# A change to a kernel

A Trainium2 kernel in Tile. Each change is traced through the code before it is run; then its result is given, and at the end why.

## The inputs

From the reference program:

~~~python
D_MODEL = 1024
BATCH = 1
SEQ = 256
DEPTH = 2
MEM_LEN = 256
EPS = 1e-6
D_FF = 2816
CONV_WIDTH = 3
CONV_CH = D_MODEL // 2
SWA_HEADS = 8
SWA_KV_HEADS = 2
SWA_HEAD_DIM = 64
WINDOW = 128
MOBA_HEADS = 8
MOBA_KV_HEADS = 4
MOBA_HEAD_DIM = D_MODEL // MOBA_HEADS
MOBA_BLOCK = 256
MOBA_TOPK = 3
MOBA_Q_CHUNK = 16
REL_BUCKETS = 32
REL_MAX_DIST = 128
REL_HEADS = SWA_HEADS
XA_HEADS = 4
XA_HEAD_DIM = 128
XA_W = XA_HEADS * XA_HEAD_DIM
N_EVEN = (DEPTH + 1) // 2
N_ODD = DEPTH // 2
SWA_Q_W = SWA_HEADS * SWA_HEAD_DIM
SWA_KV_W = SWA_KV_HEADS * SWA_HEAD_DIM
EVEN_IN = 3 * CONV_CH + SWA_Q_W + 2 * SWA_KV_W
EVEN_MIX = CONV_CH + SWA_Q_W
MOBA_Q_W = MOBA_HEADS * MOBA_HEAD_DIM
MOBA_KV_W = MOBA_KV_HEADS * MOBA_HEAD_DIM
ODD_IN = MOBA_Q_W + 2 * MOBA_KV_W
kernel_name = 'hybrid_shortconv_swa_moba_macaron'
_drawn_inputs = setup_inputs
def setup_inputs(seed: int = 0) -> dict:
    key = jax.random.key(seed)
    ks = jax.random.split(key, 32)
    f32 = jnp.float32
    def w(k, shape, fan_in):
        return jax.random.normal(k, shape, f32) * fan_in ** -0.5
    def gain(k, shape):
        return 1.0 + 0.02 * jax.random.normal(k, shape, f32)
    return {
        'x': jax.random.normal(ks[0], (BATCH, SEQ, D_MODEL), f32),
        'mem': jax.random.normal(ks[1], (BATCH, MEM_LEN, D_MODEL), f32),
        'ffn1_norm': gain(ks[2], (DEPTH, D_MODEL)),
        'ffn1_w_gate': w(ks[3], (DEPTH, D_MODEL, D_FF), D_MODEL),
        'ffn1_w_up': w(ks[4], (DEPTH, D_MODEL, D_FF), D_MODEL),
        'ffn1_w_down': w(ks[5], (DEPTH, D_FF, D_MODEL), D_FF),
        'mix_norm': gain(ks[6], (DEPTH, D_MODEL)),
        'ev_w_in': w(ks[7], (N_EVEN, D_MODEL, EVEN_IN), D_MODEL),
        'ev_conv_w': w(ks[8], (N_EVEN, CONV_WIDTH, CONV_CH), CONV_WIDTH),
        'ev_sinks': 0.5 * jax.random.normal(ks[9], (N_EVEN, SWA_HEADS), f32),
        'ev_w_out': w(ks[10], (N_EVEN, EVEN_MIX, D_MODEL), EVEN_MIX),
        'od_w_in': w(ks[11], (N_ODD, D_MODEL, ODD_IN), D_MODEL),
        'od_w_out': w(ks[12], (N_ODD, MOBA_Q_W, D_MODEL), MOBA_Q_W),
        'rel_bias': 0.2 * jax.random.normal(ks[13], (REL_BUCKETS, REL_HEADS), f32),
        'xa_norm': gain(ks[14], (DEPTH, D_MODEL)),
        'xa_w_q': w(ks[15], (DEPTH, D_MODEL, XA_W), D_MODEL),
        'xa_w_kv': w(ks[16], (DEPTH, D_MODEL, 2 * XA_W), D_MODEL),
        'xa_w_o': w(ks[17], (DEPTH, XA_W, D_MODEL), XA_W),
        'mem_norm': gain(ks[18], (D_MODEL,)),
        'ffn2_norm': gain(ks[19], (DEPTH, D_MODEL)),
        'ffn2_w_gate': w(ks[20], (DEPTH, D_MODEL, D_FF), D_MODEL),
        'ffn2_w_up': w(ks[21], (DEPTH, D_MODEL, D_FF), D_MODEL),
        'ffn2_w_down': w(ks[22], (DEPTH, D_FF, D_MODEL), D_FF),
        'final_norm': gain(ks[23], (D_MODEL,)),
    }
def setup_inputs(seed=0):
    import zlib
    import numpy as np
    out = dict(_drawn_inputs(seed))
    spreads = {}
    factors = {'ffn1_norm': 4.157,
     'ev_sinks': 5.402,
     'xa_norm': 8.0,
     'mem_norm': 8.0,
     'ffn2_norm': 6.158,
     'final_norm': 2.901}
    for name, (base, spread) in spreads.items():
        noise = np.random.default_rng([zlib.crc32(name.encode()), seed]).standard_normal(out[name].shape)
        drawn = base * np.exp(spread * noise) if base else spread * noise
        out[name] = __import__('jax').numpy.asarray(drawn.astype(out[name].dtype))
    for name, factor in factors.items():
        out[name] = (out[name] * factor).astype(out[name].dtype)
    return out
~~~

## The kernel

This version passes the check below.

~~~python
import heapq
import math
from collections import deque
from contextlib import ExitStack
from itertools import chain
import numpy as np
import concourse.bacc as bacc
import concourse.bass as bass
import concourse.tile as tile
from concourse import mybir
from concourse.bass_utils import run_bass_kernel_spmd
from concourse.masks import make_identity
F32 = mybir.dt.float32
F32R = mybir.dt.float32r
AF = mybir.ActivationFunctionType
ALU = mybir.AluOpType
AX = mybir.AxisListType
PSUM = bass.MemoryType.PSUM
DRAM = bass.MemoryType.DRAM
P = 128
D = 1024
KT = D // P
S = 256
FF = 2816
FT = FF // P
DEPTH = 2
EPS = 1e-6
NEG = -1e30
BUCKETS = 32
MAX_DIST = 128
WINDOW = 128
XA, EARLY_XA, EARLY_OD = 3, 3, 5
WARM = 9
BLK = 8
CHUNK = 16
NTILES = 4 * (2 * KT * FT + FT * KT) + KT * 18 + KT * KT + KT * 16 + KT * KT + 2 * (KT * 12 + 4 * KT)
NORMS = ["ffn1_norm", "mix_norm", "xa_norm", "ffn2_norm"]
VCOL = {(n, l): (i * DEPTH + l) * KT for i, n in enumerate(NORMS) for l in range(DEPTH)}
VCOL["mem_norm"] = len(NORMS) * DEPTH * KT
VCOL["conv"] = VCOL["mem_norm"] + KT
NVEC = VCOL["conv"] + 3 * 4
class Stream:
    AHEAD_BLOCKS = 4
    AHEAD_CHUNKS = 3
    BUFS = 5
    def __init__(self, nc, pool, src):
        self.nc, self.pool, self.src = nc, pool, src
        self.order = []
        self.raw, self.split = {}, {}
        self.n_loaded = self.n_split = 0
        self.due = deque()
        self.n_due = 0
        self.fine = False
    def load(self, cuts=(0, CHUNK)):
        c = self.n_loaded
        t = self.raw[c] = self.pool.tile([P, CHUNK * P], F32, name="raw", bufs=4)
        self.n_loaded += 1
        for i, j in zip(cuts, cuts[1:]):
            self.nc.sync.dma_start(t[:, i * P:j * P], self.src[c][:, i * P:j * P])
            yield
    def _load_to(self, n):
        while self.n_loaded < min(n, NTILES // CHUNK):
            for _ in self.load():
                pass
    def _due_to(self, n):
        while self.n_due < min(n, NTILES // BLK):
            self.due.append(self.n_due)
            self.n_due += 1
    def fill(self, cuts=None):
        if not self.due:
            return
        cuts = cuts or ((0, BLK // 2, BLK) if self.fine else (0, BLK))
        b = self.due.popleft()
        c, o = divmod(b * BLK, CHUNK)
        self._load_to(c + 1)
        raw = self.raw[c][:, o * P:(o + BLK) * P]
        hi = self.pool.tile([P, BLK * P], F32R, name="whi", bufs=self.BUFS)
        lo = self.pool.tile([P, BLK * P], F32R, name="wlo", bufs=self.BUFS)
        for i, j in zip(cuts, cuts[1:]):
            at = slice(i * P, j * P)
            self.nc.scalar.activation(hi[:, at], raw[:, at], AF.Copy)
            self.nc.vector.tensor_tensor(lo[:, at], raw[:, at], hi[:, at].bitcast(F32), op=ALU.subtract)
        self.split[b] = (hi, lo)
        self.split.pop(b - self.BUFS, None)
        self.n_split = b + 1
    def flush(self):
        while self.due:
            self.fill()
    def take(self, name, layer, row, col, n=1):
        i = len(self.order)
        for k in range(n):
            self.order.append((name, layer, row, col + k * P, 1) if n == 1 else
                              (name, layer, row, col + k % 2 * 2 * P + k // 2, 2))
        b, o = divmod(i, BLK)
        assert o + n <= BLK and n in (1, 4)
        self._load_to(b * BLK // CHUNK + 1 + self.AHEAD_CHUNKS)
        self._due_to(b + 1 + self.AHEAD_BLOCKS)
        while self.n_split <= b:
            self.fill()
        hi, lo = self.split[b]
        return hi[:, o * P:(o + n) * P], lo[:, o * P:(o + n) * P]
class Order:
    def __init__(self):
        self.t = 0.0
        self.tasks = []
        self.n = 0
    def after(self, delay, fn, cost):
        heapq.heappush(self.tasks, (self.t + delay, self.n, fn, cost))
        self.n += 1
    def run(self, fillers):
        fillers = deque(fillers)
        while self.tasks or fillers:
            if self.tasks and self.tasks[0][0] <= self.t:
                self._task()
                continue
            ready = fillers[0][0]() if fillers else math.inf
            if ready <= self.t or (fillers and not self.tasks):
                _, fn, cost = fillers.popleft()
                self.t = max(self.t, ready if ready < math.inf else self.t)
                self.t += cost
                fn()
            elif self.tasks and self.tasks[0][0] <= ready:
                self.t = self.tasks[0][0]
                self._task()
            else:
                self.t = ready
    def _task(self):
        _, _, fn, cost = heapq.heappop(self.tasks)
        self.t += cost
        fn()
def always():
    return 0.0
def paired(t):
    return t.rearrange("p (b a) -> p a b", b=2)
def halves(t):
    return t.rearrange("p (b a) -> p b a", b=2)
def unpaired(ps):
    return ps.rearrange("p (a b) -> p b a", b=2)
class Split:
    def __init__(self, t):
        v = t.rearrange("p (b m a) -> p b m a", b=2, m=2)
        self.v, self.hi, self.lo = v, v[:, :, 0], v[:, :, 1]
        self.both = paired(t)
        self.high, self.low = self.both[:, :P], self.both[:, P:]
def build(nc, tc, ctx, a):
    consts = ctx.enter_context(tc.tile_pool(name="consts", bufs=1))
    wpool = ctx.enter_context(tc.tile_pool(name="wpool", bufs=1))
    act = ctx.enter_context(tc.tile_pool(name="act", bufs=1))
    psum = ctx.enter_context(tc.tile_pool(name="psum", bufs=1, space=PSUM))
    dram = ctx.enter_context(tc.tile_pool(name="dram", bufs=1, space=DRAM))
    def acc_tile():
        return psum.tile([P, 512], F32, name="acc", bufs=4)
    def sc_tile():
        return psum.tile([P, 512], F32, name="sc", bufs=2)
    def tr_tile():
        return psum.tile([P, 512], F32, name="tr", bufs=2)
    def w1():
        return act.tile([P, S], F32, name="w1", bufs=8)
    def w2():
        return act.tile([P, 512], F32, name="w2", bufs=6)
    x = consts.tile([P, KT, S], F32, name="x")
    vecs = consts.tile([P, NVEC], F32, name="vecs")
    ws = Stream(nc, wpool, a["w"])
    nc.scalar.dma_start(vecs, a["vecs"])
    pieces = chain(ws.load((0, 3, 9, CHUNK)), ws.load((0, 8, CHUNK)))
    for k, n in ((0, 1), (1, 1), (2, 2), (4, 2), (6, 2)):
        nc.sync.dma_start(x[:, k:k + n], a["xT"][:, k:k + n])
        next(pieces)
    ws._load_to(ws.AHEAD_CHUNKS)
    ident = consts.tile([P, P], F32, name="ident")
    make_identity(nc, ident)
    ones = consts.tile([P, 1], F32, name="ones")
    nc.gpsimd.memset(ones, 1.0)
    mhalf = consts.tile([P, 2], F32, name="mhalf")
    nc.gpsimd.memset(mhalf, -0.5)
    warm = act.tile([P, 2], F32, name="ms", bufs=2)
    nc.scalar.activation(warm, mhalf, AF.Silu)
    pt = tr_tile()
    for _ in range(WARM):
        nc.tensor.matmul(pt[:, :P], ident, ident, start=True, stop=True)
    pe = Order()
    def col(key, k):
        c = VCOL[key] + k
        return vecs[:, c:c + 1]
    class Normed:
        pass
    def new_normed(key, name, n_bufs, keep=False):
        n = Normed()
        n.key = key
        n.x = [None] * KT
        n.name, n.n_bufs = name, n_bufs
        n.acc = None
        n.ready = False
        n.waiting = []
        n.keep = keep
        return n
    def normed_tile(n, k, src):
        g = col(n.key, k)
        n.x[k] = x2 = Split(act.tile([P, 2 * S], F32R, name=n.name, bufs=n.n_bufs))
        nc.scalar.activation(x2.hi, halves(src), AF.Copy, scale=g)
        nc.vector.scalar_tensor_tensor(x2.lo, halves(src), g, x2.hi.bitcast(F32), op0=ALU.mult, op1=ALU.subtract)
        if not n.ready:
            squares(n, k, src)
    def squares(n, k, src):
        if k == 0:
            n.acc = act.tile([P, S], F32, name="sqacc", bufs=2)
            nc.gpsimd.tensor_tensor(n.acc, src, src, op=ALU.mult)
            return
        sq = act.tile([P, S], F32, name="sq", bufs=2)
        if k < KT - 1:
            nc.gpsimd.tensor_tensor(sq, src, src, op=ALU.mult)
            nc.gpsimd.tensor_tensor(n.acc, n.acc, sq, op=ALU.add)
        else:
            nc.scalar.activation(sq, src, AF.Square)
            nc.vector.tensor_tensor(n.acc, n.acc, sq, op=ALU.add)
    def norm_scale(n, delay=2300):
        def sums():
            pt = tr_tile()
            for t in range(2):
                nc.tensor.matmul(pt[:, t:t + 1], n.acc[:, t * P:(t + 1) * P], ones, start=True, stop=True)
            ms = act.tile([P, 2], F32, name="ms", bufs=2)
            nc.vector.tensor_scalar(ms, pt[:, :2], 1.0 / D, EPS, op0=ALU.mult, op1=ALU.add)
            n.rcol = act.tile([P, 2], F32, name="rcolm" if n.keep else "rcol", bufs=1 if n.keep else 2)
            nc.gpsimd.tensor_tensor(n.rcol, ms, mhalf, op=ALU.pow)
            pe.after(1700, spread, 120)
        def spread():
            pt = tr_tile()
            for t in range(2):
                nc.tensor.transpose(pt[:, t * P:(t + 1) * P], n.rcol[:, t:t + 1].to_broadcast([P, P]), ident)
            n.rbc = act.tile([P, S], F32, name="rbcm" if n.keep else "rbc", bufs=1 if n.keep else 2)
            nc.scalar.activation(n.rbc, pt[:, :S], AF.Copy)
            n.ready = True
            ws.fine = False
            for fn in n.waiting:
                fn()
            n.waiting = []
        pe.after(delay, sums, 250)
    def when_scaled(n, fn):
        if n.ready:
            fn()
        else:
            n.waiting.append(fn)
    def mm(ps, w, x2, start, stop):
        nc.tensor.matmul(ps, w[0], x2.both, start=start, stop=False)
        nc.tensor.matmul(ps[:, :S], w[1], x2.high, start=False, stop=stop)
    def mm_narrow(ps, w, x2, start, stop):
        nc.tensor.matmul(ps[:, :S], w[0], x2.high, start=start, stop=False)
        nc.tensor.matmul(ps[:, :S], w[0], x2.low, start=False, stop=False)
        nc.tensor.matmul(ps[:, :S], w[1], x2.high, start=False, stop=stop)
    def join(out, ps):
        nc.scalar.activation(halves(out), unpaired(ps[:, S:]), AF.Copy)
        nc.vector.tensor_tensor(halves(out), unpaired(ps[:, :S]), halves(out), op=ALU.add)
        return out
    def group(name, layer, c, n, evac):
        cell = []
        def part(ks):
            def go():
                if ks[0] == 0:
                    cell.append(acc_tile())
                ps = cell[0]
                for k in ks:
                    mm_narrow(ps, ws.take(name, layer, k * P, c), n.x[k], k == 0, k == KT - 1)
                if ks[-1] == KT - 1:
                    src = unpaired(ps[:, :S])
                    if not n.ready:
                        src = halves(w1())
                        nc.scalar.activation(src, unpaired(ps[:, :S]), AF.Copy)
                    when_scaled(n, lambda: evac(src))
            return always, go, len(ks) * 327
        return [part(range(4)), part(range(4, 8))]
    def group_tok(name, layer, c, n, evac):
        ps = []
        def part(ks):
            def go():
                if ks[0] == 0:
                    ps.extend(acc_tile() for _ in range(2))
                for k in ks:
                    wh, wl = (paired(w) for w in ws.take(name, layer, k * P, c, 4))
                    for t in range(2):
                        xh, xl = (n.x[k].v[:, t, h] for h in range(2))
                        nc.tensor.matmul(ps[t], xh, wh, start=k == 0, stop=False)
                        nc.tensor.matmul(ps[t], xh, wl, start=False, stop=False)
                        nc.tensor.matmul(ps[t], xl, wh, start=False, stop=k == KT - 1)
                if ks[-1] == KT - 1:
                    when_scaled(n, lambda: evac(ps))
            return always, go, len(ks) * 1300
        return [part(range(k, k + 2)) for k in range(0, KT, 2)]
    def add_to_x(j, part, nxt):
        nc.vector.tensor_tensor(halves(x[:, j]), part, halves(x[:, j]), op=ALU.add)
        normed_tile(nxt, j, x[:, j])
    def split_tile(src):
        x2 = Split(act.tile([P, 2 * S], F32R, name="h", bufs=FT))
        nc.scalar.activation(x2.hi, halves(src), AF.Copy)
        nc.vector.tensor_tensor(x2.lo, halves(src), x2.hi.bitcast(F32), op=ALU.subtract)
        return x2
    def to_tokens(out):
        def go():
            for u in range(2):
                for c in range(2):
                    pt = tr_tile()
                    for k in range(4):
                        nc.tensor.transpose(pt[:, k * P:(k + 1) * P], x[:, 4 * c + k, u * P:(u + 1) * P], ident)
                    nc.scalar.activation(out[:, u, c * 512:(c + 1) * 512], pt, AF.Copy)
        return go
    def ffn(which, layer, n, nxt, first=False, last=False):
        h = [None] * FT
        cur = {}
        def gates():
            for f in range(3):
                cur[f, 0] = acc_tile()
            for k in range(KT):
                for f in range(3):
                    w = ws.take(f"{which}_w_gate", layer, k * P, f * P)
                    mm(cur[f, 0], w, n.x[k], k == 0, k == KT - 1)
            for f in range(3):
                cur[f, 0] = join(w1(), cur[f, 0])
        def gate_up(f, part, ks):
            def go():
                if ks[0] == 0:
                    cur[f, part] = acc_tile()
                ps = cur[f, part]
                w = f"{which}_w_{'up' if part else 'gate'}"
                for k in ks:
                    mm(ps, ws.take(w, layer, k * P, f * P), n.x[k], k == 0, k == KT - 1)
                if ks[-1] == KT - 1:
                    cur[f, part] = join(w1(), ps)
                    if part == 1:
                        when_scaled(n, lambda: evac(f, cur[f, 0], cur[f, 1]))
            return always, go, len(ks) * 327
        def evac(f, g, u):
            nc.vector.tensor_tensor(g, g, n.rbc, op=ALU.mult)
            nc.scalar.activation(g, g, AF.Silu)
            ws.fill()
            nc.vector.tensor_tensor(u, g, u, op=ALU.mult)
            ws.fill()
            h[f] = split_tile(u)
            ws.flush()
        def down(j):
            def go():
                ps = acc_tile()
                ws.fine = j == KT - 1
                for k in range(FT):
                    w = ws.take(f"{which}_w_down", layer, k * P, j * P)
                    (mm_narrow if ws.fine else mm)(ps, w, h[k], k == 0, k == FT - 1)
                t = w1()
                part = unpaired(ps[:, :S]) if ws.fine else halves(join(t, ps))
                nc.vector.scalar_tensor_tensor(halves(t), part, 0.5, halves(n.rbc), op0=ALU.mult, op1=ALU.mult)
                add_to_x(j, halves(t), nxt)
                ws.flush()
            return always, go, FT * 327
        def down_tok():
            late = 2 * (ws.BUFS - 1)
            half_r = act.tile([P, 2], F32, name="half_r", bufs=1)
            pe.after(30000, lambda: nc.vector.tensor_scalar(half_r, n.rcol, 0.5, None, op0=ALU.mult), 0)
            pss, got, mean = {}, {}, [EPS, EPS]
            def part(fs, *regions):
                c = regions[0][1] // 512
                def go():
                    for f in fs:
                        if (f, c) not in got:
                            got[f, c] = ws.take(f"{which}_w_down", layer, f * P, c * 512, 4)
                        for reg in regions:
                            u, c0, c1 = reg
                            if f == 0:
                                pss[reg] = (sc_tile if c == 1 and c1 - c0 == 512 else acc_tile)()[:, :c1 - c0]
                            ps = pss[reg]
                            wh, wl = (paired(w)[:, (c0 - c * 512) // 2:(c1 - c * 512) // 2] for w in got[f, c])
                            hh, hl = (h[f].v[:, u, m] for m in range(2))
                            nc.tensor.matmul(ps, hh, wh, start=f == 0, stop=False)
                            nc.tensor.matmul(ps, hh, wl, start=False, stop=False)
                            nc.tensor.matmul(ps, hl, wh, start=False, stop=f == FT - 1)
                    if fs[-1] == FT - 1:
                        for u, c0, c1 in regions:
                            evac_tok(u, slice(c0, c1), pss[u, c0, c1])
                return always, go, sum(len(fs) * (c1 - c0) * 654 // 512 for _, c0, c1 in regions)
            def evac_tok(u, at, ps):
                y = xtok[:, u, at]
                nc.vector.scalar_tensor_tensor(y, ps, half_r[:, u:u + 1], y, op0=ALU.mult, op1=ALU.add)
                ss = act.tile([P, 1], F32, name="ss", bufs=2)
                nc.scalar.activation(w2()[:, :at.stop - at.start], y, AF.Square, accum_out=ss)
                ms = act.tile([P, 1], F32, name="mean", bufs=4)
                nc.vector.tensor_scalar(ms, ss, 1.0 / D, mean[u], op0=ALU.mult, op1=ALU.add)
                mean[u] = ms
                if at.stop < D:
                    nc.gpsimd.tensor_tensor(y, y, gfin[:, at], op=ALU.mult)
                    return
                r = act.tile([P, 1], F32, name="rcol", bufs=2)
                nc.gpsimd.tensor_tensor(r, ms, mhalf[:, 0:1], op=ALU.pow)
                out = a["out"][u * P:(u + 1) * P]
                nc.scalar.activation(xtok[:, u, :512], xtok[:, u, :512], AF.Copy, scale=r)
                nc.scalar.dma_start(out[:, :512], xtok[:, u, :512])
                nc.vector.scalar_tensor_tensor(y, y, r, gfin[:, at], op0=ALU.mult, op1=ALU.mult)
                if at.start > 512:
                    y = xtok[:, u, 512:at.start]
                    nc.vector.tensor_scalar(y, y, r, None, op0=ALU.mult)
                nc.sync.dma_start(out[:, 512:], xtok[:, u, 512:])
            end = range(FT - late, FT)
            right = ((0, 512, D), (1, 512, 768), (1, 768, D))
            return [part(range(i, i + 2), (0, 0, 512), (1, 0, 512)) for i in range(0, FT, 2)] + [
                part(range(FT - late), *right)] + [part(end, reg) for reg in right]
        norm_scale(n)
        parts = (range(4), range(4, KT))
        ups = [(always, gates, 3 * KT * 327)] if first else []
        ups += [gate_up(f, part, ks) for f in range(FT) for part in range(2) for ks in parts
                if not (first and part == 0 and f < 3)]
        if last:
            xtok = act.tile([P, 2, D], F32, name="bias", bufs=1)
            gfin = act.tile([P, D], F32, name="kT", bufs=2)
            src = a["final_norm"]
            nc.sync.dma_start(gfin, bass.AP(tensor=src.tensor, offset=src.offset, ap=[[0, P], [1, D]]))
            pe.after(20000, to_tokens(xtok), 2000)
        pe.run(ups + (down_tok() if last else [down(j) for j in range(KT)]))
    def softmax(ps, spans, bias, sink):
        pr = w2()
        m = act.tile([P, 2], F32, name="m", bufs=4)
        neg = act.tile([P, 2], F32, name="neg", bufs=4)
        den = act.tile([P, 2], F32, name="den", bufs=4)
        inv = act.tile([P, 2], F32, name="inv", bufs=4)
        if bias is None:
            nc.vector.tensor_reduce(neg, ps.rearrange("p (t k) -> p t k", t=2), axis=AX.X, op=ALU.max, negate=True)
            src = ps
        else:
            for t, (a0, a1) in enumerate(spans):
                nc.vector.tensor_tensor_reduce(pr[:, a0:a1], ps[:, a0:a1], bias[:, 0 if t else P:], 1.0,
                                               NEG if sink is None else sink, ALU.add, ALU.max, m[:, t:t + 1])
            nc.vector.tensor_scalar(neg, m, -1.0, None, op0=ALU.mult)
            src = pr
        for t, (a0, a1) in enumerate(spans):
            nc.scalar.activation(pr[:, a0:a1], src[:, a0:a1], AF.Exp, bias=neg[:, t:t + 1], accum_out=den[:, t:t + 1])
        if sink is not None:
            es = act.tile([P, 2], F32, name="es", bufs=4)
            nc.scalar.activation(es, neg, AF.Exp, bias=sink)
            ws.fill()
            nc.vector.tensor_tensor(den, den, es, op=ALU.add)
        else:
            ws.fill()
        nc.vector.reciprocal(inv, den)
        for t, (a0, a1) in enumerate(spans):
            nc.vector.tensor_scalar(pr[:, a0:a1], pr[:, a0:a1], inv[:, t:t + 1], None, op0=ALU.mult)
        return pr
    CAUSAL = ((0, P), (P, 3 * P))
    FULL = ((0, S), (S, 2 * S))
    def scores(q, k, causal):
        ps = sc_tile()
        if causal:
            nc.tensor.matmul(ps[:, :P], q[:, :P], k[:, :P], start=True, stop=True)
            nc.tensor.matmul(ps[:, P:3 * P], q[:, P:], k, start=True, stop=True)
        else:
            for t in range(2):
                nc.tensor.matmul(ps[:, t * S:(t + 1) * S], q[:, t * P:(t + 1) * P], k, start=True, stop=True)
        return ps
    def turn(pr, causal):
        pt = tr_tile()
        blocks = ((0, 0), (1, 1), (2, 2)) if causal else ((0, 0), (1, 2), (2, 1), (3, 3))
        for to, at in blocks:
            nc.tensor.transpose(pt[:, to * P:(to + 1) * P], pr[:, at * P:(at + 1) * P], ident)
        n = len(blocks) * P
        out = w2()
        nc.scalar.activation(out[:, :n], pt[:, :n], AF.Copy)
        return out
    def weigh(out, v, pT, causal):
        nc.tensor.matmul(out, v(0), pT[:, :S], start=True, stop=False)
        if causal:
            nc.tensor.matmul(out[:, P:], v(1), pT[:, S:3 * P], start=False, stop=True)
        else:
            nc.tensor.matmul(out, v(1), pT[:, S:], start=False, stop=True)
    def attend(heads, done, causal, values=always):
        n = len(heads)
        state = {}
        def go_scores():
            pss = [scores(q, k, causal) for q, k, *_ in heads]
            state["p"] = [softmax(ps if not causal else ps[:, :3 * P], CAUSAL if causal else FULL, b, s)
                          for ps, (_, _, _, b, s, _) in zip(pss, heads)]
            pe.after(2600 + 1500 * n, go_turn, 250 * n)
        def go_turn():
            state["pT"] = [turn(p, causal) for p in state["p"]]
            pe.after(700 + 300 * n, go_weigh, 700 * n)
        def go_weigh():
            if values() == math.inf:
                pe.after(1500, go_weigh, 0)
                return
            out = tr_tile()[:, :S]
            for pT, (_, _, v, _, _, (r0, r1)) in zip(state["pT"], heads):
                weigh(out[r0:r1], v, pT, causal)
            done(split_tile(out))
            ws.flush()
        pe.after(900, go_scores, 660 * n if causal else 900 * n)
    def out_proj(name, layer, o, nxt, early):
        n_k = len(o)
        fillers = []
        for js, cut in ((range(0, 4), early), (range(4, 8), n_k)):
            ps = {}
            for part in (range(0, cut), range(cut, n_k)):
                if not part:
                    continue
                for j in js:
                    def ready(part=part):
                        got = [o[k] for k in part]
                        return math.inf if any(g is None for g in got) else max(g[1] for g in got)
                    def go(j=j, part=part, ps=ps):
                        if part[0] == 0:
                            ps[j] = acc_tile()
                        for k in part:
                            mm_narrow(ps[j], ws.take(name, layer, k * P, j * P), o[k][0], k == 0, k == n_k - 1)
                        if part[-1] == n_k - 1:
                            add_to_x(j, unpaired(ps[j][:, :S]), nxt)
                            ws.flush()
                    fillers.append((ready, go, len(part) * 327))
        return fillers
    line = dram.tile([2, 8, 384], F32, name="line")
    dists = dram.tile([2, P, 8, 384], F32, name="dists")
    def make_bias():
        tab = consts.tile([BUCKETS + 1, 8], F32, name="tab")
        nc.gpsimd.dma_start(tab[:BUCKETS], a["rel_bias"])
        nc.gpsimd.memset(tab[BUCKETS:BUCKETS + 1], NEG)
        sinks = consts.tile([P, 8], F32, name="sinks")
        nc.gpsimd.dma_start(sinks, bass.AP(tensor=a["ev_sinks"].tensor, offset=a["ev_sinks"].offset, ap=[[0, P], [1, 8]]))
        oh = act.tile([BUCKETS + 1, 768], F32, name="bias", bufs=1)
        nc.gpsimd.dma_start(oh, a["onehot"])
        by = act.tile([8, 768], F32, name="kT", bufs=2)
        for h in range(2):
            pt = tr_tile()
            nc.tensor.matmul(pt[:8, :384], tab, oh[:, h * 384:(h + 1) * 384], start=True, stop=True)
            nc.vector.tensor_copy(by[:, h * 384:(h + 1) * 384], pt[:8, :384])
        nc.gpsimd.dma_start(line.rearrange("w h i -> h w i"), by.rearrange("h (w i) -> h w i", w=2))
        for i in range(2):
            nc.gpsimd.dma_start(dists[i], bass.AP(tensor=line.tensor, offset=line.offset + i * 8 * 384,
                                                  ap=[[0, P], [1, 8 * 384]]).rearrange("p (h i) -> p h i", h=8))
        return sinks
    def load_bias(which):
        t = act.tile([P, 8, 256], F32, name="bias", bufs=1)
        nc.gpsimd.dma_start(t, bass.AP(tensor=dists.tensor, offset=dists.offset + which * P * 8 * 384 + 127,
                                       ap=[[8 * 384 - 1, P], [384, 8], [1, 256]]))
        return t
    def k_groups(name, layer, c, n, kT, n_heads):
        def evac(h):
            return lambda t: nc.vector.tensor_tensor(halves(kT[:, h]), t, halves(n.rbc), op=ALU.mult)
        return [f for h in range(n_heads) for f in group(name, layer, c + h * P, n, evac(h))]
    made = set()
    def v_group(name, layer, c, n, v):
        def evac(pss):
            for t, ps in enumerate(pss):
                nc.scalar.activation(v[:, t], ps, AF.Copy, scale=n.rcol[:, t:t + 1])
            made.add(id(v))
        return group_tok(name, layer, c, n, evac)
    def kv_tiles():
        return (act.tile([P, 4, S], F32, name="kT", bufs=2), act.tile([P, 2, 512], F32, name="v", bufs=2))
    def collector(o, i):
        def done(t):
            o[i] = (t, pe.t + 900)
        return done
    def even_mixer(n, nxt, bias, sinks, extra):
        kT = act.tile([P, S], F32, name="kev", bufs=1)
        v = act.tile([P, 2, P], F32, name="vev", bufs=1)
        o = [None] * 8
        def evac_k(t):
            nc.vector.tensor_tensor(halves(kT), t, halves(n.rbc), op=ALU.mult)
        def evac_v(t):
            vT = w1()
            nc.vector.tensor_tensor(halves(vT), t, halves(n.rbc), op=ALU.mult)
            def go():
                pt = tr_tile()
                for i in range(2):
                    nc.tensor.transpose(pt[:, i * P:(i + 1) * P], vT[:, i * P:(i + 1) * P], ident)
                nc.scalar.activation(v.rearrange("p t d -> p (t d)"), pt[:, :S], AF.Copy)
            pe.after(800, go, 150)
        def evac_q(i):
            def fn(t):
                q = act.tile([P, S], F32, name="q", bufs=3)
                nc.vector.scalar_tensor_tensor(halves(q), t, 64 ** -0.5, halves(n.rbc), op0=ALU.mult, op1=ALU.mult)
                heads = []
                for s in range(2):
                    r = (64 * s, 64 * s + 64)
                    h = i + 4 * s
                    heads.append((q[r[0]:r[1]], kT[r[0]:r[1]], lambda t, r=r: v[:, t, r[0]:r[1]], bias[:, h],
                                  sinks[:, h:h + 1], r))
                attend(heads, collector(o, 4 + i), True)
            return fn
        conv = {}
        def evac_c(c):
            def fn(t):
                conv[c] = act.tile([P, S], F32, name="cg", bufs=2)
                nc.vector.tensor_tensor(halves(conv[c]), t, halves(n.rbc), op=ALU.mult)
            return fn
        def evac_u(c):
            def fn(t):
                u = w1()
                nc.vector.tensor_tensor(halves(u), t, halves(n.rbc), op=ALU.mult)
                cv = act.tile([P, S + 2], F32, name="cv", bufs=2)
                nc.gpsimd.memset(cv[:, :2], 0.0)
                nc.gpsimd.tensor_tensor(cv[:, 2:], u, conv[c], op=ALU.mult)
                conv[c] = cv
            return fn
        def evac_b(c):
            def fn(t):
                cv = conv[c]
                taps = [col("conv", j * 4 + c) for j in range(3)]
                b = w1()
                nc.vector.tensor_tensor(halves(b), t, halves(n.rbc), op=ALU.mult)
                y = w1()
                nc.vector.tensor_scalar(y, cv[:, :S], taps[0], None, op0=ALU.mult)
                nc.vector.scalar_tensor_tensor(y, cv[:, 1:S + 1], taps[1], y, op0=ALU.mult, op1=ALU.add)
                nc.vector.scalar_tensor_tensor(y, cv[:, 2:S + 2], taps[2], y, op0=ALU.mult, op1=ALU.add)
                nc.vector.tensor_tensor(y, y, b, op=ALU.mult)
                collector(o, c)(split_tile(y))
                ws.flush()
            return fn
        W = "ev_w_in"
        f = group(W, 0, 2048, n, evac_k) + group(W, 0, 2176, n, evac_v)
        for i in range(4):
            f += group(W, 0, 1536 + i * P, n, evac_q(i))
        for c in range(4):
            f += group(W, 0, 512 + c * P, n, evac_c(c)) + group(W, 0, 1024 + c * P, n, evac_u(c))
            f += group(W, 0, c * P, n, evac_b(c))
        norm_scale(n)
        pe.run(f + extra + out_proj("ev_w_out", 0, o, nxt, 8))
    def odd_mixer(n, nxt, bias, extra):
        kT, v = kv_tiles()
        o = [None] * 8
        def evac_q(h):
            def fn(t):
                q = act.tile([P, S], F32, name="q", bufs=3)
                nc.vector.scalar_tensor_tensor(halves(q), t, 128 ** -0.5, halves(n.rbc), op0=ALU.mult, op1=ALU.mult)
                c = h // 2
                attend([(q, kT[:, c], lambda t: v[:, t, c * P:(c + 1) * P], bias[:, h], None, (0, P))],
                       collector(o, h), True)
            return fn
        W = "od_w_in"
        f = k_groups(W, 0, 1024, n, kT, 4) + v_group(W, 0, 1536, n, v)
        for h in range(8):
            f += group(W, 0, h * P, n, evac_q(h))
        norm_scale(n)
        pe.run(f + extra + out_proj("od_w_out", 0, o, nxt, EARLY_OD))
    def memory(layer, n, nxt, kT, v, extra):
        o = [None] * 4
        def evac_q(h):
            def fn(t):
                q = act.tile([P, S], F32, name="q", bufs=3)
                nc.vector.scalar_tensor_tensor(halves(q), t, 128 ** -0.5, halves(n.rbc), op0=ALU.mult, op1=ALU.mult)
                attend([(q, kT[:, h], lambda t: v[:, t, h * P:(h + 1) * P], None, None, (0, P))],
                       collector(o, h), False, lambda: 0.0 if id(v) in made else math.inf)
            return fn
        norm_scale(n)
        f = [group("xa_w_q", layer, h * P, n, evac_q(h)) for h in range(4)]
        f[XA:XA] = [extra]
        pe.run(list(chain(*f)) + out_proj("xa_w_o", layer, o, nxt, EARLY_XA))
    xn = lambda key: new_normed(key, "x", KT)
    n = xn(("ffn1_norm", 0))
    ws._due_to(ws.AHEAD_BLOCKS)
    for k in range(KT):
        normed_tile(n, k, x[:, k])
        if k % 2 == 0:
            ws.fill(((0, 3, 6, BLK), (0, 1, 4, BLK), (0, BLK), (0, BLK))[k // 2])
    nxt = xn(("mix_norm", 0))
    early = {}
    def biases():
        early["sinks"] = make_bias()
        early["bias"] = load_bias(0)
    mn = new_normed("mem_norm", "h", FT, keep=True)
    def load_mem():
        mem = wpool.tile([P, KT, S], F32, name="raw", bufs=4)
        nc.sync.dma_start(mem, a["memT"])
        return mem
    def mem_scale():
        mem = load_mem()
        for k in range(KT):
            squares(mn, k, mem[:, k])
        norm_scale(mn, 30000)
    pe.after(30000, biases, 0)
    pe.after(60000, mem_scale, 0)
    ffn("ffn1", 0, n, nxt, first=True)
    bias, sinks = early["bias"], early["sinks"]
    kv = {}
    def mem_keys(layer):
        kv[layer] = kv_tiles()
        pe.after(9000, lambda: [normed_tile(mn, k, m[:, k]) for m in [load_mem()] for k in range(KT)], 0)
        return k_groups("xa_w_kv", layer, 0, mn, kv[layer][0], 4)
    def mem_values(layer):
        return v_group("xa_w_kv", layer, 512, mn, kv[layer][1])
    n, nxt = nxt, xn(("xa_norm", 0))
    even_mixer(n, nxt, bias, sinks, mem_keys(0))
    bias = load_bias(1)
    n, nxt = nxt, xn(("ffn2_norm", 0))
    memory(0, n, nxt, *kv[0], mem_values(0))
    n, nxt = nxt, xn(("ffn1_norm", 1))
    ffn("ffn2", 0, n, nxt)
    n, nxt = nxt, xn(("mix_norm", 1))
    ffn("ffn1", 1, n, nxt)
    n, nxt = nxt, xn(("xa_norm", 1))
    odd_mixer(n, nxt, bias, mem_keys(1))
    n, nxt = nxt, xn(("ffn2_norm", 1))
    memory(1, n, nxt, *kv[1], mem_values(1))
    ffn("ffn2", 1, nxt, None, last=True)
    assert len(ws.order) == NTILES, (len(ws.order), NTILES)
    return ws.order
def onehot():
    dist = 255 - np.arange(384)
    n = np.maximum(dist, 0)
    exact = BUCKETS // 2
    nf = np.maximum(n, 1).astype(np.float32)
    large = exact + (np.log(nf / np.float32(exact)) / np.float32(math.log(MAX_DIST / exact))
                     * np.float32(BUCKETS - exact)).astype(np.int32)
    bucket = np.where(n < exact, n, np.minimum(large, BUCKETS - 1))
    rows = np.zeros((BUCKETS + 1, 2, 384), np.float32)
    for w, ok in enumerate(((dist >= 0) & (dist < WINDOW), dist >= 0)):
        row = np.where(ok, bucket, BUCKETS)
        rows[row, w, np.arange(384)] = 1.0
    return rows.reshape(BUCKETS + 1, 768)
def tokens_last(m):
    return np.ascontiguousarray(m.reshape(S, KT, P).transpose(2, 1, 0))
def kernel(**inputs):
    inp = {k: np.asarray(v) for k, v in inputs.items()}
    nc = bacc.Bacc("TRN2", target_bir_lowering=False, num_devices=1)
    shapes = {"w": (NTILES // CHUNK, P, CHUNK * P), "xT": (P, KT, S), "memT": (P, KT, S), "vecs": (P, NVEC), "final_norm": (1, D),
              "rel_bias": (BUCKETS, 8), "ev_sinks": (1, 8), "onehot": (BUCKETS + 1, 768)}
    a = {k: nc.dram_tensor(f"in_{k}", s, F32, kind="ExternalInput").ap() for k, s in shapes.items()}
    a["out"] = nc.dram_tensor("out", (S, D), F32, kind="ExternalOutput").ap()
    with tile.TileContext(nc, schedule_with_timeline_sim=True) as tc, ExitStack() as ctx:
        order = build(nc, tc, ctx, a)
    heads = np.concatenate([np.r_[i * 64:i * 64 + 64, (i + 4) * 64:(i + 4) * 64 + 64] for i in range(4)])
    cols = np.r_[0:1536, 1536 + heads, 2048:2304]
    rows = np.r_[0:512, 512 + heads]
    w = {k: inp[k] for k in inp if "_w_" in k}
    w["ev_w_in"] = inp["ev_w_in"][:, :, cols]
    w["ev_w_out"] = inp["ev_w_out"][:, rows]
    stream = np.empty((NTILES // CHUNK, P, CHUNK, P), inp["x"].dtype)
    for i, (name, layer, r, c, step) in enumerate(order):
        stream[i // CHUNK, :, i % CHUNK] = w[name][layer, r:r + P, c:c + P * step:step]
    vecs = [inp[n][l].reshape(KT, P) for n in NORMS for l in range(DEPTH)]
    vecs += [inp["mem_norm"].reshape(KT, P)]
    vecs += [inp["ev_conv_w"][0].reshape(12, P)]
    arrays = {
        "w": stream.reshape(shapes["w"]),
        "xT": tokens_last(inp["x"][0]),
        "memT": tokens_last(inp["mem"][0]),
        "vecs": np.ascontiguousarray(np.concatenate(vecs).T),
        "final_norm": inp["final_norm"].reshape(1, D),
        "rel_bias": np.ascontiguousarray(inp["rel_bias"]),
        "ev_sinks": np.ascontiguousarray(inp["ev_sinks"]),
        "onehot": onehot(),
    }
    r = run_bass_kernel_spmd(nc, [{f"in_{k}": v for k, v in arrays.items()}], core_ids=[0])
    return r.results[0]["out"].reshape(1, S, D)
~~~

## The check

Each version is built for the chip and then run in the instruction-level simulator with its race detector on. The run must end, and the outputs must be finite and agree with the reference within bounds. A version can fail by a data race, a semaphore race, a deadlock, NaN or inf, wrong values, a read of memory that it has not written, or a refusal by the build. The simulator fills memory that was never written with NaN and refuses most reads of bytes that still belong to an earlier tile. Tile gives a tile its slot at its first write; tiles of one tag take their slots in the order in which the code first writes them, while other ready work may be reordered; a deadlock over slots is found when the kernel is built. The race detector takes semaphore waits and drains, with what follows from them, as order. Queue order serves between TensorE's matmuls and transposes, except in the row-tile case below; on another engine it does not order a compute instruction's write after an earlier compute instruction's read, whatever the distance. It also counts as data races, when nothing orders them, two engines on one PSUM bank and 32-partition quadrant, reads included; two matmuls from different row tiles of one tiling mode into one bank and quadrant; and two Pool instructions in which different Q7 cores both read or both write the same 16 partitions, the cores being counted from each operand's start partition. A wait on an engine's compute instruction covers its earlier compute instructions. Most reads of SBUF or PSUM bytes last written under another tensor's name are refused, padding included.

## Change 1, to the kernel above

~~~diff
--- before.py
+++ after.py
@@ -158,6 +158,8 @@
         return act.tile([P, S], F32, name="w1", bufs=8)
     def w2():
         return act.tile([P, 512], F32, name="w2", bufs=6)
+    def p2():
+        return act.tile([P, 512], F32R, name="p2", bufs=4)
     x = consts.tile([P, KT, S], F32, name="x")
     vecs = consts.tile([P, NVEC], F32, name="vecs")
     ws = Stream(nc, wpool, a["w"])
@@ -421,7 +423,7 @@
             src = ps
         else:
             for t, (a0, a1) in enumerate(spans):
-                nc.vector.tensor_tensor_reduce(pr[:, a0:a1], ps[:, a0:a1], bias[:, 0 if t else P:], 1.0,
+                nc.vector.tensor_tensor_reduce(pr[:, a0:a1], ps[t], bias[:, 0 if t else P:], 1.0,
                                                NEG if sink is None else sink, ALU.add, ALU.max, m[:, t:t + 1])
             nc.vector.tensor_scalar(neg, m, -1.0, None, op0=ALU.mult)
             src = pr
@@ -469,7 +471,7 @@
         state = {}
         def go_scores():
             pss = [scores(q, k, causal) for q, k, *_ in heads]
-            state["p"] = [softmax(ps if not causal else ps[:, :3 * P], CAUSAL if causal else FULL, b, s)
+            state["p"] = [softmax([ps[:, a0:a1] for a0, a1 in CAUSAL] if causal else ps, CAUSAL if causal else FULL, b, s)
                           for ps, (_, _, _, b, s, _) in zip(pss, heads)]
             pe.after(2600 + 1500 * n, go_turn, 250 * n)
         def go_turn():
@@ -485,6 +487,61 @@
             done(split_tile(out))
             ws.flush()
         pe.after(900, go_scores, 660 * n if causal else 900 * n)
+    turned = []
+    def attend_two(q, k2, v2, biases, sinks, done):
+        state = {}
+        def go_scores():
+            q2 = Split(p2())
+            nc.scalar.activation(q2.hi, halves(q), AF.Copy)
+            nc.vector.tensor_tensor(q2.lo, halves(q), q2.hi.bitcast(F32), op=ALU.subtract)
+            both = [sc_tile(), sc_tile()]
+            for t in range(2):
+                ps = both[t][:, :(t + 1) * S]
+                kh, kl = (paired(k)[:, :(t + 1) * P] for k in k2)
+                qh, ql = (q2.v[:, t, m] for m in range(2))
+                nc.tensor.matmul(ps, qh, kh, start=True, stop=False)
+                nc.tensor.matmul(ps, qh, kl, start=False, stop=False)
+                nc.tensor.matmul(ps, ql, kh, start=False, stop=True)
+            state["p"] = [softmax([ps[:, :(t + 1) * S].rearrange("p (k s) -> p s k", s=2)[:, s] for t, ps in enumerate(both)],
+                                  CAUSAL, biases[s], sinks[s]) for s in range(2)]
+            pe.after(5600, go_turn, 700)
+        def go_turn():
+            if turned:
+                pe.after(400, go_turn, 0)
+                return
+            turned.append(True)
+            first, last = tr_tile(), tr_tile()
+            for s, pr in enumerate(state["p"]):
+                for to, at in ((0, 0), (1, 1)):
+                    nc.tensor.transpose(first[:, s * S + to * P:s * S + (to + 1) * P], pr[:, at * P:(at + 1) * P], ident)
+            for s, pr in enumerate(state["p"]):
+                nc.tensor.transpose(last[:, s * P:(s + 1) * P], pr[:, 2 * P:3 * P], ident)
+            hi, lo, end = p2(), p2(), p2()
+            nc.scalar.activation(hi, first, AF.Copy)
+            nc.vector.tensor_tensor(lo, first, hi.bitcast(F32), op=ALU.subtract)
+            end = Split(end)
+            nc.scalar.activation(end.hi, halves(last[:, :S]), AF.Copy)
+            nc.vector.tensor_tensor(end.lo, halves(last[:, :S]), end.hi.bitcast(F32), op=ALU.subtract)
+            state["pT"] = (paired(hi), paired(lo)), (end.high, end.low)
+            pe.after(1600, go_weigh, 1000)
+        def go_weigh():
+            turned.clear()
+            out = tr_tile()
+            for t, (ph, pl) in enumerate(state["pT"]):
+                ps = out if t == 0 else out[:, S:]
+                vh, vl = v2(t)
+                nc.tensor.matmul(ps, vh, ph, start=t == 0, stop=False)
+                nc.tensor.matmul(ps, vh, pl, start=False, stop=False)
+                nc.tensor.matmul(ps, vl, ph, start=False, stop=t == 1)
+            x2 = Split(act.tile([P, 2 * S], F32R, name="h", bufs=FT))
+            for s in range(2):
+                r = slice(64 * s, 64 * s + 64)
+                src = halves(out.rearrange("p (q s) -> p s q", s=2)[r, s])
+                nc.scalar.activation(x2.hi[r], src, AF.Copy)
+                nc.vector.tensor_tensor(x2.lo[r], src, x2.hi[r].bitcast(F32), op=ALU.subtract)
+            done(x2)
+            ws.flush()
+        pe.after(1400, go_scores, 1000)
     def out_proj(name, layer, o, nxt, early):
         n_k = len(o)
         fillers = []
@@ -549,12 +606,23 @@
         def done(t):
             o[i] = (t, pe.t + 900)
         return done
-    def even_mixer(n, nxt, bias, sinks, extra):
-        kT = act.tile([P, S], F32, name="kev", bufs=1)
-        v = act.tile([P, 2, P], F32, name="vev", bufs=1)
+    def kv2_tiles():
+        k = act.tile([P, 4 * S], F32R, name="kT", bufs=2)
+        for s in range(4):
+            r = slice(64 * (1 - s % 2), 64 * (1 - s % 2) + 64)
+            nc.gpsimd.memset(k[r, s * S:(s + 1) * S].bitcast(F32), 0.0)
+        v = act.tile([P, 2 * S], F32R, name="v", bufs=2)
+        return (k[:, :2 * S], k[:, 2 * S:]), (v[:, :S], v[:, S:])
+    def even_mixer(n, nxt, bias, sinks, kv2, extra):
+        k2, v2 = kv2
         o = [None] * 8
         def evac_k(t):
+            kT = w1()
             nc.vector.tensor_tensor(halves(kT), t, halves(n.rbc), op=ALU.mult)
+            for s in range(2):
+                r, at = slice(64 * s, 64 * s + 64), slice(s * S, (s + 1) * S)
+                nc.scalar.activation(k2[0][r, at], kT[r], AF.Copy)
+                nc.vector.tensor_tensor(k2[1][r, at], kT[r], k2[0][r, at].bitcast(F32), op=ALU.subtract)
         def evac_v(t):
             vT = w1()
             nc.vector.tensor_tensor(halves(vT), t, halves(n.rbc), op=ALU.mult)
@@ -562,19 +630,15 @@
                 pt = tr_tile()
                 for i in range(2):
                     nc.tensor.transpose(pt[:, i * P:(i + 1) * P], vT[:, i * P:(i + 1) * P], ident)
-                nc.scalar.activation(v.rearrange("p t d -> p (t d)"), pt[:, :S], AF.Copy)
+                nc.scalar.activation(v2[0], pt[:, :S], AF.Copy)
+                nc.vector.tensor_tensor(v2[1], pt[:, :S], v2[0].bitcast(F32), op=ALU.subtract)
             pe.after(800, go, 150)
         def evac_q(i):
             def fn(t):
-                q = act.tile([P, S], F32, name="q", bufs=3)
+                q = act.tile([P, S], F32, name="q", bufs=2)
                 nc.vector.scalar_tensor_tensor(halves(q), t, 64 ** -0.5, halves(n.rbc), op0=ALU.mult, op1=ALU.mult)
-                heads = []
-                for s in range(2):
-                    r = (64 * s, 64 * s + 64)
-                    h = i + 4 * s
-                    heads.append((q[r[0]:r[1]], kT[r[0]:r[1]], lambda t, r=r: v[:, t, r[0]:r[1]], bias[:, h],
-                                  sinks[:, h:h + 1], r))
-                attend(heads, collector(o, 4 + i), True)
+                attend_two(q, k2, lambda t: [v[:, t * P:(t + 1) * P] for v in v2], [bias[:, i], bias[:, i + 4]],
+                           [sinks[:, h:h + 1] for h in (i, i + 4)], collector(o, 4 + i))
             return fn
         conv = {}
         def evac_c(c):
@@ -619,7 +683,7 @@
         o = [None] * 8
         def evac_q(h):
             def fn(t):
-                q = act.tile([P, S], F32, name="q", bufs=3)
+                q = act.tile([P, S], F32, name="q", bufs=2)
                 nc.vector.scalar_tensor_tensor(halves(q), t, 128 ** -0.5, halves(n.rbc), op0=ALU.mult, op1=ALU.mult)
                 c = h // 2
                 attend([(q, kT[:, c], lambda t: v[:, t, c * P:(c + 1) * P], bias[:, h], None, (0, P))],
@@ -635,7 +699,7 @@
         o = [None] * 4
         def evac_q(h):
             def fn(t):
-                q = act.tile([P, S], F32, name="q", bufs=3)
+                q = act.tile([P, S], F32, name="q", bufs=2)
                 nc.vector.scalar_tensor_tensor(halves(q), t, 128 ** -0.5, halves(n.rbc), op0=ALU.mult, op1=ALU.mult)
                 attend([(q, kT[:, h], lambda t: v[:, t, h * P:(h + 1) * P], None, None, (0, P))],
                        collector(o, h), False, lambda: 0.0 if id(v) in made else math.inf)
@@ -678,7 +742,7 @@
     def mem_values(layer):
         return v_group("xa_w_kv", layer, 512, mn, kv[layer][1])
     n, nxt = nxt, xn(("xa_norm", 0))
-    even_mixer(n, nxt, bias, sinks, mem_keys(0))
+    even_mixer(n, nxt, bias, sinks, kv2_tiles(), mem_keys(0))
     bias = load_bias(1)
     n, nxt = nxt, xn(("ffn2_norm", 0))
     memory(0, n, nxt, *kv[0], mem_values(0))
~~~

### Trace

1. Hunks in order.
 - New tag `p2` ([P,512] F32R, 4 bufs).
 - `softmax` takes `ps[t]`, and `go_scores` of `attend` passes a list of slices.
 - `attend_two` is added: `sc`, `tr`, `p2`, `h` tiles and a `turned` flag.
 - `kv2_tiles` is added on tags `kT` and `v`; `kev` and `vev` disappear.
 - `evac_k` and `evac_v` write hi/lo pairs, and `evac_q` calls `attend_two`.
 - `q` goes from 3 to 2 bufs in three places.
 - The call site passes `kv2_tiles()`.

2. SBUF space per partition.
 - consts: 8192 + 352 + 512 + 4·32 = 9184.
 - wpool: raw 32768 + whi 20480 + wlo 20480 = 73728.
 - act before: w1 8192, w2 12288, x 16384, h 45056, sqacc 2048, sq 2048, rbc 2048, rbcm 1024, bias 8192, kT 8192, v 8192, q 3072, cg 2048, cv 2·1056 = 2112, kev and vev 2048. That is 122944, plus 32 small buffers at 32 bytes (1024) = 123968.
 - After: +8192 −2048 −1024 = 129088.
 - Total 212000. The Trainium skill's SBUF page gives 224 − 16, about 208 KiB, usable. It fits with about 800 bytes to spare. The new `kT` tile is 4·256·4 = 4096 bytes and the new `v` is 2048, neither above its tag's size.

3. `softmax` shapes. In `attend`, CAUSAL slices have widths 128 and 256, equal to `pr[:, a0:a1]`. With `bias is None` the call still passes the whole `ps`, as `ps.rearrange` needs. In `attend_two`, t=0 gives 256 columns viewed as `p s k` with k=128; t=1 gives 512 with k=256. Picking `[:, s]` gives a step of 2 fp32, a legal PSUM read with only `bias` as the other tensor. Widths match the spans.

4. Do score columns hold (key, head)? `k2[0]` is [P,512] with head s in columns s·256..; `paired(k)` makes column 2·key+s. `evac_k` writes rows 64s..64s+63 of block s. `kv2_tiles` zeroes, for s=0..3, rows 64,0,64,0 onward in blocks 0..3: exactly the complements, for hi (0,1) and lo (2,3). Each column therefore contracts only its own head's 64 rows, and every byte of both operands is written before a matmul reads it. `q2.v[:, t, m]` is tokens t·128.., hi or lo. The three products hh, hl, lh run start to stop in one bank; t=1 fills exactly 512 fp32.

5. The memset is `k[r, ...].bitcast(F32)` on a tile later read as F32R. Does that make a bad operand? Zero is the same number in either dtype, and the name stays that of the same tile. Whether some build check demands an F32R producer for F32R operands is not in the printed lines, and the Trainium skill does not say; it remains a risk without a deciding line.

6. Pool cores on these memsets: start 64 has core 0 writing 64–79, whereas a full-width Pool square has core 4 there. Is this a conflict? The squares write `sq` and `n.acc`, different bytes. The four memsets are disjoint from one another, and equal starts use equal cores. Already `nc.gpsimd.memset(tab[BUCKETS:BUCKETS + 1], NEG)` starts at partition 32 while full-width Pool writes to other tiles are its neighbours. On these lines no shared bytes are written by two cores, but a detector blind to bytes would be a concern.

7. Slots of `kT`: first writes are `by`, k2 (memset), `kT` of memory 0, then the odd and memory-1 tiles, then `gfin`. With two slots, k2 can sit beside `by`, and memory 0 takes the slot of `by`, whose only reader is the `line` DMA. The next ones follow k2's last score and memory 0's scores, both traced earlier. `v` runs likewise: v2, memory 0, odd and memory 1.

8. `q` with 2 bufs. In `even_mixer`, K and V groups come first, so the norm is ready before q. Each q then has a group of 2616 between it and the next, with scores due after 1400. In `memory`, sums run about 2616–2866 and spread is due at 4566; the second group finishes at 5482 before it, so two q tiles are written together at about 5602. Scores for both are due at 6502; the next half-group ends at 6910, then both score tasks run before the third q. Two slots suffice.

9. `p2` slots. A trip writes q2, then hi, lo, end. `turned` keeps a second `go_turn` from tracing until `go_weigh` clears it, so at most three are held between turn and weigh, leaving one for the next q2. That q2 is freed by score matmuls, which need only `sc` banks freed by the earlier softmax. The last trip clears the flag, so the 400 re-post ends. `pr` tiles: two per trip with about two trips open, against six w2 buffers. No cycle appears.

10. `sc` and `tr`: both `sc` tiles go to one trip, and softmax reads them in the same call. `first` and `last` are evacuated inside `go_turn`, so `out` in `go_weigh` finds a bank. ACT and DVE read `first` in turn; Tile orders engines on one bank.

11. Weighing. `first` column s·256+token holds key block 0; `paired(hi)` streams column 2·token+s. `last` column s·128+q holds block 1 for queries 128..255; `end.high` streams 2·q+s into `out[:, S:]`, which begins at 2·128. Only t=0's first matmul has start, over the full bank, so later ones add. Rows 64s.. with column parity s are the wanted head; the opposite products are never read. `halves` gives [64,2,128], equal to `x2.hi[r]`. Both row halves of the `h` tile are written.

12. V: `pt[:, :S]` has token block i in columns i·128, so `v[:, t*P:(t+1)*P]` is [key, d]. Its task is due 800 after V's evacuation, long before the first weigh. Every name the `evac_q` lambdas use is bound in `even_mixer`.

13. No step found a failure. The riskiest new accesses are the F32-bitcast memsets feeding F32R matmuls: their bytes are closed by `r = slice(64 * (1 - s % 2), ...)`, their dtype is not closed by any printed line. The margin of about 800 bytes comes second. The forecast is a pass, with a build refusal as the main alternative.

Verdict before the run: it passes the check (chance of passing: 72 in 100).

### Result

The version passed the check. It also gave the right result on a Trainium2 chip.

## Why change 1 passed

A near version deadlocked:

~~~text
DeadlockException: Deadlock detected!
Tile bias_3439 (needed by I-3440, InstDMACopy from kernel.py::581) is waiting for a slot of tag 'bias' (without tag= or offset=, a tile's tag is its name) of pool 'act' (bufs=1); all of that tag's slots are held by bias_520.
Tile tr_2500 (needed by I-2505, InstMatmult from kernel.py::511) is waiting for a slot of tag 'tr' (without tag= or offset=, a tile's tag is its name) of pool 'psum' (bufs=2); all of that tag's slots are held by tr_2442, tr_2499.
[cut]
~~~

From that version to this one (the hunks that bear on the fault; 3 others are left out):

~~~diff
--- before.py
+++ after.py
@@ -159,4 +159,6 @@
     def w2():
         return act.tile([P, 512], F32, name="w2", bufs=6)
+    def p2():
+        return act.tile([P, 512], F32R, name="p2", bufs=4)
     x = consts.tile([P, KT, S], F32, name="x")
     vecs = consts.tile([P, NVEC], F32, name="vecs")
@@ -486,8 +488,9 @@
             ws.flush()
         pe.after(900, go_scores, 660 * n if causal else 900 * n)
+    turned = []
     def attend_two(q, k2, v2, biases, sinks, done):
         state = {}
         def go_scores():
-            q2 = Split(act.tile([P, 2 * S], F32R, name="q2", bufs=2))
+            q2 = Split(p2())
             nc.scalar.activation(q2.hi, halves(q), AF.Copy)
             nc.vector.tensor_tensor(q2.lo, halves(q), q2.hi.bitcast(F32), op=ALU.subtract)
@@ -504,4 +507,8 @@
             pe.after(5600, go_turn, 700)
         def go_turn():
+            if turned:
+                pe.after(400, go_turn, 0)
+                return
+            turned.append(True)
             first, last = tr_tile(), tr_tile()
             for s, pr in enumerate(state["p"]):
@@ -510,5 +517,5 @@
             for s, pr in enumerate(state["p"]):
                 nc.tensor.transpose(last[:, s * P:(s + 1) * P], pr[:, 2 * P:3 * P], ident)
-            hi, lo, end = (act.tile([P, 512], F32R, name="w2", bufs=6) for _ in range(3))
+            hi, lo, end = p2(), p2(), p2()
             nc.scalar.activation(hi, first, AF.Copy)
             nc.vector.tensor_tensor(lo, first, hi.bitcast(F32), op=ALU.subtract)
@@ -519,4 +526,5 @@
             pe.after(1600, go_weigh, 1000)
         def go_weigh():
+            turned.clear()
             out = tr_tile()
             for t, (ph, pl) in enumerate(state["pT"]):
~~~

The weak point is the turn of a pair of heads. Run by hand, `Order` traces three `go_scores` before the first `go_turn`, so six `pr` tiles fill all six `w2` slots. The near version also drew `hi, lo, end` from `w2`. The first trip's transposes free two slots, for `hi` and `lo`; `end` then needs one held by the second trip's `pr`. That `pr` is released only after its transposes into `first` and `last`.

The message fits: tr_2500 (likely the second trip's `last`) waits while tr_2442 (likely the first trip's `last`, unevacuated for want of `end`) and tr_2499 (likely the second `first`) hold both slots. bias_3439 waits behind the stalled readers of bias_520.

`hi, lo, end = p2(), p2(), p2()` breaks that cycle. A second remains: the second turn comes due before the first weigh, and six `p2` tiles would want four slots while `first` and `last` keep the bank `out` needs. `if turned:` with `turned.clear()` closes it (without the guard: not run). The rule, from the check's text: a slot is granted at first write, in code order within a tag. A chip run also gave the right result.

The trace in hindsight. Step 9 decided it, through the guard and the separate `p2` tag, but did not derive that a turn would come due early. Step 9's "about two trips open" is false: counting costs from the mixer's start, scores run at 10984, 13292 and 18216, before the first turn, so three trips are open and the six `w2` slots are exactly full. Its conclusion survives, because the first turn's transposes free two before the fourth trip's `pr`. Step 2 recounts to 212000, about 800 below the usable limit of about 212,800; step 8's 4566, 5602, 6502 and 6910 also recount. Step 5 rested on an unseen builder rule, and step 6 left a doubt about Pool cores. Step 6's ground, that the bytes differ, is not the check's: its text counts different cores that both write the same 16 partitions and does not ask for shared bytes, so only order between the memsets and the full-width Pool writes can clear them, and step 6 traced none. The build, the simulator and the chip run settle step 5 for this kernel; the check's pass settles step 6 for the detector.

To carry over. When a change adds tiles between a producer and its release, run the trace-time scheduler by hand to count how many trips open before the first release, then check each tag's slots, SBUF and PSUM together, for a cycle between trips.
